# Order of the spatial-mixing steps and the set of blocks transposed off the tensor engine in the second layer's gating unit

A Trainium2 kernel in Tile, reviewed for correctness before it was run.

## The reference

~~~python
import math
import jax, jax.numpy as jnp
from jax import lax
import numpy as np
D_MODEL = 2048
BATCH = 1
SEQ = 256
DEPTH = 2
DEC_BATCH = 8
DEC_SEQ = 8
PAST_LEN = 2048
PAGE_SIZE = 128
GLA_HEADS = 4
GLA_KEY_DIM = D_MODEL // 2
GLA_VAL_DIM = D_MODEL
GLA_HEAD_K = GLA_KEY_DIM // GLA_HEADS
GLA_HEAD_V = GLA_VAL_DIM // GLA_HEADS
GLA_GATE_RANK = 16
GLA_GATE_TAU = 16.0
GLA_CHUNK = 64
GLA_IN_WIDTH = 2 * GLA_KEY_DIM + 2 * GLA_VAL_DIM + GLA_GATE_RANK
SG_WIDTH = D_MODEL
SG_GROUPS = 8
SG_GROUP_DIM = SG_WIDTH // SG_GROUPS
SG_CHUNK = 128
D_FF = 4 * D_MODEL
N_MIXERS = 2
N_GLA = (DEPTH + 1) // 2
N_SG = DEPTH // 2
DEEPNORM_ALPHA = (2.0 * DEPTH) ** 0.25
DEEPNORM_BETA = (8.0 * DEPTH) ** -0.25
LN_EPS = 1e-5
HEAD_NORM_EPS = 1e-6
kernel_name = "gla_gmlp_hybrid_deepnorm_step"
def layer_norm(x, g, b):
    xf = x.astype(jnp.float32)
    mu = jnp.mean(xf, axis=-1, keepdims=True)
    var = jnp.mean(jnp.square(xf - mu), axis=-1, keepdims=True)
    return ((xf - mu) * lax.rsqrt(var + LN_EPS) * g + b).astype(x.dtype)
def gla_chunked(q, k, v, log_a, s0):
    bsz, t, h, _ = q.shape
    dv = v.shape[-1]
    c = min(GLA_CHUNK, t)
    n = -(-t // c)
    pad = n * c - t
    def prep(a):
        a = jnp.pad(a.astype(jnp.float32), ((0, 0), (0, pad), (0, 0), (0, 0)))
        return a.reshape(bsz, n, c, h, a.shape[-1]).transpose(1, 0, 3, 2, 4)
    qc, kc, vc, gc = prep(q), prep(k), prep(v), prep(log_a)
    causal = jnp.tril(jnp.ones((c, c), dtype=bool))
    def step(s, inp):
        qi, ki, vi, gi = inp
        b = jnp.cumsum(gi, axis=-2)
        b_last = b[..., -1:, :]
        q_dec = qi * jnp.exp(b)
        k_inv = ki * jnp.exp(-b)
        k_to_end = ki * jnp.exp(b_last - b)
        scores = jnp.where(causal, jnp.einsum('bhtk,bhsk->bhts', q_dec, k_inv), 0.0)
        o = (jnp.einsum('bhtk,bhkv->bhtv', q_dec, s)
             + jnp.einsum('bhts,bhsv->bhtv', scores, vi))
        s_new = (jnp.exp(b_last[..., 0, :])[..., None] * s
                 + jnp.einsum('bhsk,bhsv->bhkv', k_to_end, vi))
        return s_new, o
    s_fin, o = lax.scan(step, s0.astype(jnp.float32), (qc, kc, vc, gc))
    o = o.transpose(1, 0, 3, 2, 4).reshape(bsz, n * c, h, dv)[:, :t]
    return o, s_fin
def gla_mixer(x, w_in, w_gate, b_gate, norm_g, w_out, s0):
    bsz, t, _ = x.shape
    proj = x @ w_in
    q, k, v, r, g_low = jnp.split(
        proj, [GLA_KEY_DIM, 2 * GLA_KEY_DIM, 2 * GLA_KEY_DIM + GLA_VAL_DIM,
               2 * GLA_KEY_DIM + 2 * GLA_VAL_DIM], axis=-1)
    q = q.reshape(bsz, t, GLA_HEADS, GLA_HEAD_K) * (GLA_HEAD_K ** -0.5)
    k = k.reshape(bsz, t, GLA_HEADS, GLA_HEAD_K)
    v = v.reshape(bsz, t, GLA_HEADS, GLA_HEAD_V)
    gate_logit = (g_low @ w_gate + b_gate).astype(jnp.float32)
    log_a = (jax.nn.log_sigmoid(gate_logit) / GLA_GATE_TAU).reshape(bsz, t, GLA_HEADS, GLA_HEAD_K)
    o, s_fin = gla_chunked(q, k, v, log_a, s0)
    o = o * lax.rsqrt(jnp.mean(jnp.square(o), axis=-1, keepdims=True) + HEAD_NORM_EPS) * norm_g
    o = o.reshape(bsz, t, GLA_VAL_DIM).astype(x.dtype) * jax.nn.silu(r)
    return o @ w_out, s_fin.astype(s0.dtype)
def sg_mixer(x, w_in, b_in, v_norm_g, v_norm_b, w_spatial, b_spatial, w_out):
    bsz, t, _ = x.shape
    z = jax.nn.gelu(x @ w_in + b_in, approximate=False)
    u, v = jnp.split(z, 2, axis=-1)
    v = layer_norm(v, v_norm_g, v_norm_b)
    n = -(-t // SG_CHUNK)
    pad = n * SG_CHUNK - t
    vp = jnp.pad(v, ((0, 0), (0, pad), (0, 0))).reshape(bsz, n, SG_CHUNK, SG_GROUPS, SG_GROUP_DIM)
    causal = jnp.tril(jnp.ones((SG_CHUNK, SG_CHUNK), dtype=bool))
    w_causal = jnp.where(causal, w_spatial, 0.0).astype(v.dtype)
    mixed = jnp.einsum('gts,bnsgd->bntgd', w_causal, vp) + b_spatial.T[:, :, None]
    mixed = mixed.reshape(bsz, n * SG_CHUNK, SG_WIDTH)[:, :t]
    return (u * mixed) @ w_out, v
def sq_relu_mlp(x, w1, w2):
    return jnp.square(jax.nn.relu(x @ w1)) @ w2
def setup_inputs(seed: int = 0) -> dict:
    key = jax.random.key(seed)
    ks = jax.random.split(key, 24)
    nrm = lambda k, shape, s: jax.random.normal(k, shape, jnp.float32) * s
    return {
        "x_prompt": nrm(ks[0], (BATCH, SEQ, D_MODEL), 1.0),
        "x_sample": nrm(ks[1], (DEC_BATCH, DEC_SEQ, D_MODEL), 1.0),
        "state_gla": nrm(ks[2], (N_GLA, DEC_BATCH, GLA_HEADS, GLA_HEAD_K, GLA_HEAD_V), 1.0),
        "gla_w_in": nrm(ks[3], (N_GLA, D_MODEL, GLA_IN_WIDTH), D_MODEL ** -0.5),
        "gla_w_gate": nrm(ks[4], (N_GLA, GLA_GATE_RANK, GLA_KEY_DIM), GLA_GATE_RANK ** -0.5),
        "gla_b_gate": nrm(ks[5], (N_GLA, GLA_KEY_DIM), 0.1),
        "gla_norm_g": 1.0 + nrm(ks[6], (N_GLA, GLA_HEADS, GLA_HEAD_V), 0.02),
        "gla_w_out": nrm(ks[7], (N_GLA, GLA_VAL_DIM, D_MODEL), GLA_VAL_DIM ** -0.5 * DEEPNORM_BETA),
        "sg_w_in": nrm(ks[8], (N_SG, D_MODEL, 2 * SG_WIDTH), D_MODEL ** -0.5),
        "sg_b_in": nrm(ks[9], (N_SG, 2 * SG_WIDTH), 0.02),
        "sg_v_norm_g": 1.0 + nrm(ks[10], (N_SG, SG_WIDTH), 0.02),
        "sg_v_norm_b": nrm(ks[11], (N_SG, SG_WIDTH), 0.02),
        "sg_w_spatial": nrm(ks[12], (N_SG, SG_GROUPS, SG_CHUNK, SG_CHUNK), SG_CHUNK ** -0.5),
        "sg_b_spatial": 1.0 + nrm(ks[13], (N_SG, SG_GROUPS, SG_CHUNK), 0.02),
        "sg_w_out": nrm(ks[14], (N_SG, SG_WIDTH, D_MODEL), SG_WIDTH ** -0.5 * DEEPNORM_BETA),
        "mlp_w1": nrm(ks[15], (DEPTH, D_MODEL, D_FF), D_MODEL ** -0.5),
        "mlp_w2": nrm(ks[16], (DEPTH, D_FF, D_MODEL), D_FF ** -0.5 * DEEPNORM_BETA),
        "ln1_g": 1.0 + nrm(ks[17], (DEPTH, D_MODEL), 0.02),
        "ln1_b": nrm(ks[18], (DEPTH, D_MODEL), 0.02),
        "ln2_g": 1.0 + nrm(ks[19], (DEPTH, D_MODEL), 0.02),
        "ln2_b": nrm(ks[20], (DEPTH, D_MODEL), 0.02),
    }
def reference(x_prompt, x_sample, state_gla, gla_w_in, gla_w_gate, gla_b_gate, gla_norm_g,
              gla_w_out, sg_w_in, sg_b_in, sg_v_norm_g, sg_v_norm_b, sg_w_spatial,
              sg_b_spatial, sg_w_out, mlp_w1, mlp_w2, ln1_g, ln1_b, ln2_g, ln2_b):
    def run(x, gla_state0):
        new_gla, new_v = [], []
        for i in range(DEPTH):
            j = i // N_MIXERS
            if i % N_MIXERS == 0:
                h, s = gla_mixer(x, gla_w_in[j], gla_w_gate[j], gla_b_gate[j], gla_norm_g[j],
                                 gla_w_out[j], gla_state0[j])
                new_gla.append(s)
            else:
                h, v_rows = sg_mixer(x, sg_w_in[j], sg_b_in[j], sg_v_norm_g[j], sg_v_norm_b[j],
                                     sg_w_spatial[j], sg_b_spatial[j], sg_w_out[j])
                new_v.append(v_rows)
            x = layer_norm(DEEPNORM_ALPHA * x + h, ln1_g[i], ln1_b[i])
            x = layer_norm(DEEPNORM_ALPHA * x + sq_relu_mlp(x, mlp_w1[i], mlp_w2[i]), ln2_g[i], ln2_b[i])
        return x, jnp.stack(new_gla), jnp.stack(new_v)
    zero_state = jnp.zeros((N_GLA, x_prompt.shape[0], GLA_HEADS, GLA_HEAD_K, GLA_HEAD_V), state_gla.dtype)
    y_prompt, new_state_gla_prompt, _ = run(x_prompt, zero_state)
    y_sample, new_state_gla_sample, new_sg_v_sample = run(x_sample, state_gla)
    return (y_prompt, y_sample, new_state_gla_prompt, new_state_gla_sample, new_sg_v_sample)
_drawn_inputs = setup_inputs
def setup_inputs(seed=0):
    import zlib
    import numpy as np
    out = dict(_drawn_inputs(seed))
    spreads = {}
    factors = {'gla_norm_g': 22.099, 'sg_v_norm_g': 8.079, 'sg_v_norm_b': 8.262, 'sg_b_spatial': 26.13}
    for name, (base, spread) in spreads.items():
        noise = np.random.default_rng([zlib.crc32(name.encode()), seed]).standard_normal(out[name].shape)
        drawn = base * np.exp(spread * noise) if base else spread * noise
        out[name] = __import__('jax').numpy.asarray(drawn.astype(out[name].dtype))
    for name, factor in factors.items():
        out[name] = (out[name] * factor).astype(out[name].dtype)
    return out
~~~

## The kernel before

This version passed the check below.

Parts that the change does not touch are left out, as marked.

~~~python
from contextlib import ExitStack
import concourse.bass as bass
import concourse.tile as tile
from concourse import mybir
from concourse._compat import with_exitstack
from concourse.masks import make_identity
F32 = mybir.dt.float32
F32R = mybir.dt.float32r
I32 = mybir.dt.int32
AF = mybir.ActivationFunctionType
ALU = mybir.AluOpType
AX = mybir.AxisListType
P = 128
D = 2048
KT = D // P
TP = 256
DB, DS = 8, 8
T = TP + DB * DS
TW = T + 2
H = 4
DK, DV = 256, 512
CH = 64
NCH = TP // CH
ALPHA = (2.0 * 2) ** 0.25
LN_EPS = 1e-5
HEAD_EPS = 1e-6
TAU = 16.0
UK = 4
UN = 256
NU = KT // UK
WARM = 9
LINE = 64
BIG = KT * T + LINE
V_BG, V_NG = 0, 8
V_L1G, V_L1B, V_L2G, V_L2B = 24, 56, 88, 120
V_SB, V_SG, V_SBB = 152, 184, 200
V_N = 216
class Ring:
    def __init__(self, pool, tag):
        self.pool, self.tag, self.gap = pool, tag, False
    def part(self, p, name):
        t = self.pool.tile([P, UK, UN], F32R, tag=p + self.tag, name=name)
        if not self.gap:
            self.pool.tile([P, LINE // 4], F32, tag="gap", name=name + "_gap", bufs=1)
# ... lines 45 to 58 left out
def step_kernel(ctx: ExitStack, tc: tile.TileContext, A):
# ... lines 60 to 64 left out
    cp = ctx.enter_context(tc.tile_pool(name="cp", bufs=1))
    big = ctx.enter_context(tc.tile_pool(name="big", bufs=1))
    wraw = ctx.enter_context(tc.tile_pool(name="wraw", bufs=3))
    wa = ctx.enter_context(tc.tile_pool(name="wa", bufs=4))
    mm = ctx.enter_context(tc.tile_pool(name="mm", bufs=4, space=bass.MemoryType.PSUM))
    gls = ExitStack()
    gl = gls.enter_context(tc.tile_pool(name="gl", bufs=4, space=bass.MemoryType.PSUM))
# ... lines 72 to 76 left out
    def mmtile(n=T):
        if mx is not None:
            banks[0] = (banks[0] + 1) % 6
        return (mx if banks[0] > 3 else mm).tile([P, n], F32, tag="mm", name=nm("mm"), padded_shape=[P, 512])
    def gltile(n=512):
        return gl.tile([P, n], F32, tag="gl", name=nm("gl"), padded_shape=[P, 512])
    vec = cp.tile([P, V_N], F32, tag="vec", name="vec")
    nc.gpsimd.dma_start(vec[:], A["vec"])
    ident = cp.tile([P, P], F32, tag="ident", name="ident")
    make_identity(nc, ident[:])
    ones = cp.tile([P, P], F32, tag="ones", name="ones")
    nc.vector.memset(ones[:], 1.0)
    ones_r = cp.tile([P, P], F32R, tag="ones_r", name="ones_r")
    nc.vector.memset(ones_r[:].bitcast(F32), 1.0)
    eps_l = cp.tile([P, 1], F32, tag="epsl", name="eps_l")
    nc.vector.memset(eps_l[:], LN_EPS)
    eps_h = cp.tile([P, 1], F32, tag="epsh", name="eps_h")
    nc.vector.memset(eps_h[:], HEAD_EPS)
    cp.tile([P, LINE - 8], F32, tag="fill", name="fill")
    def col(c):
        return vec[:, c : c + 1]
    def unit(w, row0, q, col0, ring):
        raw = wraw.tile([P, UK, UN], F32, tag="raw", name=nm("raw"))
# ... lines 100 to 102 left out
        units[0] += 1
        step = 2 if units[0] <= 2 else UK
        for k in range(0, UK, step):
            nc.sync.dma_start(raw[:, k : k + step, :], src[:, k : k + step, :])
        step = 1 if units[0] == 1 else step
        for k in range(0, UK, step):
            ks = slice(k, k + step)
            if units[0] == 1:
                before_unit(k)
# ... lines 112 to 142 left out
    def rsqrt(out, src, scale, eps, eps_t, pool):
        w = pool.tile([P, T], F32, tag="nw", name=nm("nw"), bufs=1)
        y = pool.tile([P, T], F32, tag="ny", name=nm("ny"), bufs=1)
# ... lines 146 to 152 left out
    C_Q, C_K, C_V, C_R = 0, H * DK, 2 * H * DK, 2 * H * DK + H * DV
    def bigtile(tag, dt, name, width=T):
        t = (lp if tag == "b1" else big).tile([P, BIG], dt, tag=tag, name=nm(name))
# ... lines 156 to 162 left out
    gp = gst.enter_context(tc.tile_pool(name="gp", bufs=1))
    g2 = gst.enter_context(tc.tile_pool(name="g2", bufs=2))
    g3 = gst.enter_context(tc.tile_pool(name="g3", bufs=4))
    xT = A["xT"].rearrange("(k p) t -> p k t", p=P)
    def x_in(q):
        raws = []
        for k in range(4 * q, 4 * q + 4, 2):
            raw = g3.tile([P, 2, DV], F32, tag="st", name=nm("xr"))
# ... lines 171 to 182 left out
    smask = gp.tile([P, T], F32, tag="smask", name="smask")
# ... lines 184 to 187 left out
    mf = gp.tile([P, DV], F32, tag="kip", name="mf")[:, 0 : W0 + W1]
# ... lines 189 to 192 left out
    mask_p = gp.tile([P, W0 + W1], I32, tag="maskp", name="mask_p")
    nc.vector.tensor_copy(mask_p[:], mf)
    ms2 = []
    for c in range(2):
        m = gp.tile([P, 4, DS], F32, tag=f"ms{c}", name=f"ms{c}")
# ... lines 198 to 204 left out
    mask_s = gp.tile([P, 4, DS], I32, tag="masks", name="mask_s")
    nc.vector.tensor_copy(mask_s[:], ms2[0][:])
    scp = gp.tile([P, W0 + W1], F32, tag="scp", name="scp")
    nc.gpsimd.memset(scp[:], 0.0)
    scs = gp.tile([P, 2, 32], F32, tag="scs", name="scs")
    nc.gpsimd.memset(scs[:], 0.0)
    scst = gp.tile([P, 2, P], F32R, tag="scst", name="scst")
    nc.gpsimd.memset(scst[:].bitcast(F32), 0.0)
    QW = P + DS
    qm = gp.tile([P, 2, DB * QW], F32R, tag="qm", name="qm")
    nc.gpsimd.memset(qm[:].bitcast(F32), 0.0)
    fac = gp.tile([P, 2, 9], F32, tag="fac", name="fac")
    nc.vector.memset(fac[:], 1.0)
    kz = gp.tile([P, 4, 2, 2, P], F32R, tag="kz", name="kz")
    nc.gpsimd.memset(kz[:].bitcast(F32), 0.0)
    glow = gp.tile([96, T], F32R, tag="glow", name="glow")
    wgr = gp.tile([P, 2, TP], F32, tag="sq", name="wgr")[:, 0, :].rearrange("p (k n) -> p k n", n=16)
    wg2 = gp.tile([96, H * DK], F32R, tag="wg2", name="wg2")
    def load_gates():
        nc.sync.dma_start(wgr, A["gla_w_low"])
        wgr2 = gp.tile([P, 4, DV], F32, tag="vtp", name="wgr2")[:].rearrange("p a b -> p (a b)")[:, 0 : H * DK]
# ... lines 226 to 229 left out
    def low_gate():
        wgp = []
        for i in range(2):
            t = g3.tile([P, 2, DV], F32R, tag="st", name=nm("wgp"))
# ... lines 234 to 249 left out
    SO = A["o_state_s"]
# ... lines 251 to 262 left out
    class Head:
# ... lines 264 to 266 left out
        def tiles(hd):
            hd.qd = gp.tile([P, 2, T], F32, tag="qd", name=nm("qd"))
            hd.qx = gp.tile([P, 2, 5 * CH], F32, tag="qx", name=nm("qx"))
            hd.kip = gp.tile([P, 2, TP], F32, tag="kip", name=nm("kip"))
            hd.kte = gp.tile([P, 2, T], F32, tag="kte", name=nm("kte"))
            hd.kis = gp.tile([P, 2, DB, 4, DS], F32, tag="kis", name=nm("kis"))
            hd.ktp = gp.tile([P, 2, 2, P], F32, tag="ktp", name=nm("ktp"))
            hd.va = gp.tile([P, 2, 2, 2, 2, P], F32, tag="vtp", name=nm("va"))
# ... lines 275 to 280 left out
        def gate_logits(hd):
            hd.dec = g2.tile([P, 2, NCH + DB], F32, tag="dec", name=nm("dec"))
            for kt in range(2):
                hd.eb[kt] = g2.tile([P, T], F32, tag="eb", name=nm("eb"))
                hd.ei[kt] = g2.tile([P, T], F32, tag="ei", name=nm("ei"))
# ... lines 286 to 292 left out
        def gate_sums(hd):
            for kt in range(2):
                b = g = hd.eb[kt]
                mn = hd.ei[kt]
                hd.ee[kt] = ee = g2.tile([P, T], F32, tag="ee", name=nm("ee"))
# ... lines 298 to 324 left out
        def blocks(hd, pool, tag):
            return pool.tile([P, 4, TP], F32, tag=tag, name=nm("blk"))
        def ev_k(hd, kt, ps):
# ... lines 328 to 336 left out
            kend = g2.tile([P, TP], F32, tag="vfm", name=nm("kend"), bufs=1)
            nc.vector.tensor_mul(chunks(kend[:]), chunks(kte[:, 0:TP]),
                                 fac[:, kt, 5:9].unsqueeze(2).to_broadcast([P, NCH, CH]))
            kst = g2.tile([P, DB, 4, DS], F32, tag="vst", name=nm("kst"))
# ... lines 341 to 368 left out
        def ev_v(hd, vt, ps):
# ... lines 370 to 373 left out
            vst = g2.tile([P, DB, 4, DS], F32, tag="vst", name=nm("vst"))
# ... lines 375 to 410 left out
        def project_r(hd, side):
            hd.sr = []
            def ev(n, ps):
                sr = g2.tile([P, T], F32, tag="sr", name=nm("sr"), bufs=4)
# ... lines 415 to 444 left out
        def prompt_o(hd, i):
            h = hd.h
            if i == 0:
                hd.s1 = gp.tile([P, T], F32, tag="s1", name=nm("s1"))
# ... lines 449 to 456 left out
            sq = gp.tile([P, 2, TP], F32, tag="sq", name=nm("sq"))
# ... lines 458 to 463 left out
        def prompt_state(hd, kt):
            if kt == 0:
                hd.S = g3.tile([P, 2, DV], F32, tag="st", name=nm("S"))
# ... lines 467 to 487 left out
        def load(hd, b):
            hd.st[b] = g3.tile([P, 2, DV], F32, tag="st", name=nm("st"))
# ... lines 490 to 494 left out
        def sample_step(hd, b, kt):
# ... lines 496 to 499 left out
            sth = g2.tile([P, DV], F32R, tag="sth", name=nm("sth"))
            stl = g2.tile([P, DV], F32R, tag="stl", name=nm("stl"))
# ... lines 502 to 512 left out
        def sample_o(hd):
            h, s1 = hd.h, hd.s1
            os_ = gp.tile([P, DV], F32, tag="sq", name=nm("os"))
# ... lines 516 to 523 left out
            sq = g2.tile([P, 4, DB * DS], F32, tag="vfm", name=nm("sq"), bufs=1)
# ... lines 525 to 528 left out
            hd.rs = gp.tile([P, T], F32, tag="rs", name=nm("rs"))
# ... lines 530 to 563 left out
    def second_half():
# ... lines 565 to 569 left out
        gl = ctx.enter_context(tc.tile_pool(name="gs", bufs=2, space=bass.MemoryType.PSUM))
        mx = ctx.enter_context(tc.tile_pool(name="mx", bufs=2, space=bass.MemoryType.PSUM))
        banks[0] = 3
        lp = ctx.enter_context(tc.tile_pool(name="lp", bufs=1))
        l2 = ctx.enter_context(tc.tile_pool(name="l2", bufs=2))
        wb = ctx.enter_context(tc.tile_pool(name="wb", bufs=4))
        rings.append(Ring(wb, "b"))
        wb.tile([P, LINE // 4], F32, tag="fill", name="fill_b", bufs=1)
        z = lp.tile([P, KT, T], F32, tag="z", name="z")
        lp.tile([P, 3 * LINE // 4], F32, tag="fill", name="fill_l")
        for q in range(2):
            nc.gpsimd.dma_start(z[:, 8 * q : 8 * q + 8, :], xT[:, 8 * q : 8 * q + 8, :])
    class Norm:
        def __init__(self, src, vg, vb, raw=None, last=False):
            self.src, self.vg, self.vb, self.last = src, vg, vb, last
            self.A = lp.tile([P, T], F32, tag="stA", name=nm("stA"))
            self.Q = lp.tile([P, T], F32, tag="stQ", name=nm("stQ"))
            self.c = lp.tile([P, T], F32, tag="stc", name=nm("stc"))
            self.raw = None
            if raw is not None:
                self.raw = gh, gl_ = parts(raw, "dg", TW)
            if raw is not None and not last:
                for j, v in enumerate((vg, vb)):
                    one = slice(T + j, T + j + 1)
                    full = vec[:, v : v + KT].unsqueeze(2)
                    nc.scalar.copy(gh[:, :, one], full)
                    nc.vector.tensor_sub(gl_[:, :, one], full, gh[:, :, one].bitcast(F32))
        def square(self, j):
            s = l2.tile([P, T], F32, tag="s", name=nm("s"))
            nc.scalar.activation(s[:], self.src[:, j, 0:T], AF.Square)
            return s
        def total(self, x):
            hi = l2.tile([P, T], F32R, tag="r", name=nm("hi"))
            lo = l2.tile([P, T], F32R, tag="f", name=nm("lo"))
            nc.scalar.copy(hi[:], x)
            nc.vector.tensor_sub(lo[:], x, hi[:].bitcast(F32))
            p = gltile(T)
            nc.tensor.matmul(p[:], ones_r[:], lo[:], start=True, stop=False)
            nc.tensor.matmul(p[:], ones_r[:], hi[:], start=False, stop=not self.last)
            return p
        def take(self, j):
            A_, Q_, d = self.A[:], self.Q[:], self.src[:, j, 0:T]
            s = self.square(j) if j else None
            if j == 0:
                nc.scalar.copy(A_, d)
                nc.scalar.activation(Q_, d, AF.Square)
            elif j < KT - 2 or not self.last:
                nc.vector.tensor_add(A_, A_, d)
                nc.vector.tensor_add(Q_, Q_, s[:])
            if j == KT - (3 if self.last else 1):
                self.pA, self.pQ = self.total(A_), self.total(Q_)
            if j >= KT - 2 and self.last:
                nc.tensor.matmul(self.pA[:], ones[:], d, start=False, stop=(j == KT - 1))
                nc.tensor.matmul(self.pQ[:], ones[:], s[:], start=False, stop=(j == KT - 1))
            if self.raw is not None:
                gh, gl_ = self.raw[0][:, j, 0:T], self.raw[1][:, j, 0:T]
                g = 1.0 if self.last else col(self.vg + j)
                nc.scalar.activation(gh, d, AF.Identity, scale=g)
                nc.vector.scalar_tensor_tensor(gl_, d, g, gh.bitcast(F32), op0=ALU.mult, op1=ALU.subtract)
        def add(self, j):
            h_ = KT // 2
            if j == 0:
                return
            if j == 1:
                nc.vector.tensor_add(self.A[:], self.src[:, 0, 0:T], self.src[:, 1, 0:T])
            elif j < h_ - 1:
                nc.vector.tensor_add(self.A[:], self.A[:], self.src[:, j, 0:T])
            elif j >= h_:
                self.take(j)
            else:
                a = l2.tile([P, T], F32R, tag="r", name=nm("a"))
                nc.vector.tensor_add(a[:], self.A[:], self.src[:, j, 0:T])
                p = gltile(T)
                nc.tensor.matmul(p[:], ones_r[:], a[:], start=True, stop=True)
                nc.scalar.activation(self.c[:], p[:], AF.Copy, scale=1.0 / (h_ * P))
                for i in range(h_):
                    nc.vector.tensor_sub(self.src[:, i, 0:T], self.src[:, i, 0:T], self.c[:])
                    self.take(i)
        def close(self, between=lambda: None):
            m2 = l2.tile([P, T], F32, tag="m2", name=nm("m2"), bufs=1)
            self.nd = lp.tile([P, T], F32, tag="nd", name=nm("nd"))
            self.rstd = lp.tile([P, T], F32, tag="rstd", name=nm("rstd"))
            nc.scalar.activation(m2[:], self.pA[:], AF.Square, scale=1.0 / D)
            nc.scalar.activation(self.nd[:], self.pA[:], AF.Copy, scale=-1.0 / D)
            nc.vector.scalar_tensor_tensor(m2[:], self.pQ[:], 1.0 / D, m2[:], op0=ALU.mult, op1=ALU.subtract)
            between()
            rsqrt(self.rstd[:], m2[:], 1.0, LN_EPS, eps_l, l2)
        def apply(self, j, yh=None, yl=None):
            y = self.src[:, j, 0:T]
            t = l2.tile([P, T], F32, tag="t", name=nm("t"), bufs=3)
            nc.vector.tensor_add(t[:], self.nd[:], y)
            nc.vector.scalar_tensor_tensor(t[:], t[:], col(self.vg + j), self.rstd[:], op0=ALU.mult, op1=ALU.mult)
            if yh is not None:
                nc.scalar.activation(yh[:, j, 0:T], t[:], AF.Identity, bias=col(self.vb + j))
            nc.scalar.activation(y, t[:], AF.Identity, bias=col(self.vb + j))
            if yh is not None:
                nc.vector.tensor_sub(yl[:, j, 0:T], y, yh[:, j, 0:T].bitcast(F32))
        def correct(self, ps):
            wgb = l2.tile([P, 2], F32, tag="wgb", name=nm("wgb"), bufs=4)
            nc.scalar.copy(wgb[:], ps[:, T:TW])
            t = l2.tile([P, T], F32, tag="t", name=nm("t"), bufs=3)
            nc.vector.scalar_tensor_tensor(t[:], self.nd[:], wgb[:, 0:1], ps[:, 0:T], op0=ALU.mult, op1=ALU.add)
            nc.vector.tensor_mul(t[:], t[:], self.rstd[:])
            return t, wgb[:, 1:2]
    def gemm(w, row0, col0, rh, rl, evict, quad=False, side=None, before=None, before_last=None):
        i = 0
        while i < D // UN:
            n2 = 2 if quad and i == 0 else 1
            group(w, row0, [col0 + (i + m) * UN for m in range(n2)], rh, rl,
                  lambda n, ps, i=i: evict(2 * i + n, ps), side, before=before if i == 0 else before_last if i == D // UN - 1 else None)
            i += n2
    def gemm_of(norm, out, w, col0, evict_raw, evict):
        yh, yl = parts(out, "y")
        norm.close()
        side = Side([lambda j=j: norm.apply(j, yh, yl) for j in range(KT)], 3 * NU)
        group(w, 0, (col0, col0 + UN), *norm.raw, evict_raw, side, width=TW)
        side.flush()
        for i in range(2, D // UN):
            group(w, 0, (col0 + i * UN,), yh, yl, lambda n, ps, i=i: evict(2 * i + n, ps))
        return yh, yl
    def residual_gemm(w, rh, rl, row0, scale, vg, vb, raw, quad=False, side=None, before=None, last=False):
        norm = None
        def evict(j, ps):
            nonlocal norm
            if j == 0:
                norm = Norm(z, vg, vb, raw, last)
            zj = z[:, j, :]
            if j < KT // 2:
                nc.vector.scalar_tensor_tensor(zj, zj, scale, ps[:], op0=ALU.mult, op1=ALU.add)
            else:
                nc.vector.tensor_add(zj, zj, ps[:])
            norm.add(j)
            if j == KT // 2 - 1:
                for i in range(KT // 2, KT):
                    zi = z[:, i, :]
                    nc.vector.scalar_tensor_tensor(zi, zi, scale, norm.c[:], op0=ALU.mult, op1=ALU.subtract)
        gemm(w, row0, 0, rh, rl, evict, quad, side, before)
        return norm
    def mlp(i, norm, y_in, h_in, vg, vb, raw, last=False):
        w1, w2 = A["mlp_w1"][i], A["mlp_w2"][i]
        NC_ = 4
        for c in range(NC_):
            hs = []
            def sq_relu(j, x, r):
                if not hs:
                    hs.extend(parts(h_in, "h"))
                hh, hl = hs
                f = l2.tile([P, T], F32, tag="f", name=nm("f"))
                nc.vector.scalar_tensor_tensor(f[:], x, 0.0, r[:], op0=ALU.max, op1=ALU.mult)
                nc.scalar.copy(hh[:, j, 0:T], f[:])
                nc.vector.tensor_sub(hl[:, j, 0:T], f[:], hh[:, j, 0:T].bitcast(F32))
            def evict(j, ps):
                r = l2.tile([P, T], F32, tag="r", name=nm("r"))
                nc.scalar.activation(r[:], ps[:], AF.Relu)
                sq_relu(j, ps[:], r)
            def evict_raw(j, ps):
                t, wb_ = norm.correct(ps)
                r = l2.tile([P, T], F32, tag="r", name=nm("r"))
                nc.scalar.activation(r[:], t[:], AF.Relu, bias=wb_)
                sq_relu(j, r[:], r)
            if c == 0:
                yh, yl = gemm_of(norm, y_in, w1, 0, evict_raw, evict)
            else:
                gemm(w1, 0, c * D, yh, yl, evict)
            if c < NC_ - 1:
                def evz(j, ps, s=ALPHA if c == 0 else 1.0):
                    nc.vector.scalar_tensor_tensor(z[:, j, :], z[:, j, :], s, ps[:], op0=ALU.mult, op1=ALU.add)
                gemm(w2, c * D, 0, *hs, evz)
            else:
                return residual_gemm(w2, *hs, c * D, 1.0, vg, vb, raw, last=last)
    def before(q):
        if q == NU - 1:
            second_half()
        else:
            split_o(range(UK * q, UK * (q + 1)))
    norm = residual_gemm(A["gla_w_out"], oh, ol, 0, ALPHA, V_L1G, V_L1B, "b", quad=True,
                         side=side, before=before)
    norm = mlp(0, norm, "a", "b", V_L2G, V_L2B, "a")
    nv = v = wsT = bb = wss = u_st = vb = None
    def spatial():
        nonlocal wsT, bb, wss, u_st, vb
        bs = bigtile("a1", F32, "bsp", TW).rearrange("p k t -> p (k t)")
        wsT = bs[:, 0 : 8 * P].rearrange("p (g t) -> p g t", g=8)
        bb = bs[:, 8 * P : 16 * P].rearrange("p (g t) -> p g t", g=8)
        wss = bs[:, 16 * P : 20 * P].rearrange("p (g t) -> p g t", g=8)
        u_st = bs[:, 20 * P : 20 * P + 5 * T].rearrange("p (g t) -> p g t", g=5)
        vb = bs[:, 20 * P + 5 * T : 26 * P + 5 * T].rearrange("p (j t) -> p j t", j=2)
        nc.gpsimd.dma_start(wsT, A["sg_wT"])
        nc.gpsimd.affine_select(out=wsT, in_=wsT, compare_op=ALU.is_ge, fill=0.0, base=0,
                                pattern=[[0, 8], [1, P]], channel_multiplier=-1)
        nc.gpsimd.dma_start(bb, A["sg_bs"].partition_broadcast(P))
        nc.vector.memset(wss, 0.0)
        for b in range(DB):
            nc.gpsimd.dma_start(wss[DS * b : DS * (b + 1), :, DS * b : DS * (b + 1)],
                                A["sg_wT"][0:DS, :, 0:DS])
        nc.gpsimd.affine_select(out=wss, in_=wss, compare_op=ALU.is_ge, fill=0.0, base=0,
                                pattern=[[0, 8], [1, 64]], channel_multiplier=-1)
    def put_v(j, x, bias):
        nonlocal v, nv
        if j == 0:
            v = bigtile("a0", F32, "v")
            nv = Norm(v, V_SG, V_SBB)
        vj = v[:, j, 0:T]
        nc.scalar.activation(vj, x, AF.Gelu, bias=bias)
        if j >= KT // 2:
            nc.vector.tensor_sub(vj, vj, nv.c[:])
        nv.add(j)
        if j == 3:
            spatial()
    def ev_v_raw(j, ps):
        t, wb_ = norm.correct(ps)
        bias = l2.tile([P, 1], F32, tag="bias", name=nm("bias"))
        nc.vector.tensor_add(bias[:], wb_, col(V_SB + KT + j))
        put_v(j, t[:], bias[:])
    yh, yl = gemm_of(norm, "b", A["sg_w_in"], D, ev_v_raw, lambda j, ps: put_v(j, ps[:], col(V_SB + KT + j)))
    nv.close()
    oV = A["o_vT"].rearrange("(k p) t -> p k t", p=P)
    nc.vector.memset(vb[:, :, T:], 0.0)
    vts = {}
    MOVED = (2, 6, 10, 14)
    def mix2(j0):
        for j in range(j0, j0 + 2):
            nv.apply(j)
            if j0 in MOVED:
                nc.vector.transpose(vb[:, j - j0, 0:T], v[:, j, 0:T])
        nc.gpsimd.dma_start(oV[:, j0 : j0 + 2, :], v[:, j0 : j0 + 2, TP:T])
        vts[j0] = l2.tile([P, 6, P], F32, tag="vt", name=nm("vt"))
        if j0 in MOVED:
            for q in range(4):
                gather(vts[j0][:].rearrange("p n f -> p (n f)"), vb.rearrange("p j t -> p (j t)"), q)
    def by_pe(j):
        pt = gltile(3 * P)
        nc.vector.memset(pt[64:P, 2 * P :], 0.0)
        for i in range(3):
            c = slice(i * P, min((i + 1) * P, T))
            nc.tensor.transpose(pt[0 : c.stop - c.start, i * P : (i + 1) * P], v[:, j, c], ident[:])
        nc.scalar.copy(vts[j - j % 2][:, 3 * (j % 2) : 3 * (j % 2) + 3, :], pt[:].rearrange("p (b f) -> p b f", f=P))
    def mix(j):
        g = j // 2
        if j - j % 2 not in MOVED:
            by_pe(j)
        vt = vts[j // 2 * 2][:, 3 * (j % 2) : 3 * (j % 2) + 3, :]
        pm = gltile(T)
        for blk in range(2):
            nc.tensor.matmul(pm[:, blk * P : (blk + 1) * P], vt[:, blk, :], wsT[:, g, :], start=True, stop=True)
        nc.tensor.matmul(pm[:, TP:T], vt[:, 2, :], wss[:, g, :], start=True, stop=True)
        return pm, g
    def mixed(j, pm, g):
        for blk in range(2):
            nc.vector.tensor_add(v[:, j, blk * P : (blk + 1) * P], pm[:, blk * P : (blk + 1) * P], bb[:, g, :])
        nc.vector.tensor_add(
            v[:, j, TP:T].rearrange("p (b t) -> p b t", t=DS),
            pm[:, TP:T].rearrange("p (b t) -> p b t", t=DS),
            bb[:, g : g + 1, 0:DS].to_broadcast([P, DB, DS]),
        )
    def ev_u(j, ps):
        u = u_st[:, j % 5, :]
        nc.scalar.activation(u, ps[:], AF.Gelu, bias=col(V_SB + j))
        nc.vector.tensor_mul(v[:, j, 0:T], v[:, j, 0:T], u)
    steps = []
    for step in "n0 n2 m0 m1 n4 n6 m2 m3 m4 m5 n8 n10 m6 m7 m8 m9 n12 n14 m10 m11 m12 m13 m14 m15".split():
        j = int(step[1:])
        steps.append((lambda j=j: mix2(j)) if step[0] == "n" else lambda j=j: mixed(j, *mix(j)))
    side = Side(steps, 6 * NU)
    ph, pl = yh, yl
    def split_p(ks):
        for k in ks:
            nc.scalar.copy(ph[:, k, 0:T], v[:, k, 0:T])
            nc.vector.tensor_sub(pl[:, k, 0:T], v[:, k, 0:T], ph[:, k, 0:T].bitcast(F32))
    def before_last(q):
        if q:
            split_p(range(UK * (q - 1), UK * q))
    gemm(A["sg_w_in"], 0, 0, yh, yl, ev_u, side=side, before_last=before_last)
    split_p(range(UK * (NU - 1), KT))
    norm = residual_gemm(A["sg_w_out"], ph, pl, 0, ALPHA, V_L1G + KT, V_L1B + KT, "a", quad=True)
    norm = mlp(1, norm, "b", "a", V_L2G + KT, V_L2B + KT, "b", last=True)
    on_pool = (5, 9)
    dh, dl = norm.raw
    ps = {}
    t_pool = l2.tile([P, T], F32, tag="s", name="t_pool")
    ident_r = l2.tile([P, P], F32R, tag="s", name="ident_r")
    nc.gpsimd.tensor_copy(ident_r[:], ident[:])
    def put_d(j):
        ps[j] = mmtile()
        nc.tensor.matmul(ps[j][:], ident_r[:], dl[:, j, 0:T], start=True, stop=False)
        nc.tensor.matmul(ps[j][:], ident_r[:], dh[:, j, 0:T], start=False, stop=False)
    on_pe = [j for j in range(KT) if j not in on_pool]
    nh = l2.tile([P, T], F32R, tag="r", name="nh")
    nl = l2.tile([P, T], F32R, tag="f", name="nl")
    def split_mean():
        nc.scalar.copy(nh[:], norm.nd[:])
        nc.vector.tensor_sub(nl[:], norm.nd[:], nh[:].bitcast(F32))
    norm.close(split_mean)
    for j in on_pe[:6]:
        put_d(j)
    oT = A["o_yT"].rearrange("(k p) t -> p k t", p=P)
    m_pool = l2.tile([P, T], F32, tag="vt", name="m_pool")
    nc.gpsimd.tensor_mul(m_pool[:], norm.nd[:], norm.rstd[:])
    for j in range(KT):
        y, g, b = z[:, j, :], col(norm.vg + j), col(norm.vb + j)
        if j in on_pool:
            nc.gpsimd.tensor_mul(t_pool[:], y, norm.rstd[:])
            nc.gpsimd.tensor_add(t_pool[:], t_pool[:], m_pool[:])
            nc.gpsimd.tensor_scalar(y, t_pool[:], g, b, op0=ALU.mult, op1=ALU.add)
        else:
            if j not in ps:
                put_d(j)
            t = l2.tile([P, T], F32, tag="t", name=nm("t"), bufs=3)
            nc.tensor.matmul(ps[j][:], ident_r[:], nl[:], start=False, stop=False)
            nc.tensor.matmul(ps[j][:], ident_r[:], nh[:], start=False, stop=True)
            nc.vector.scalar_tensor_tensor(t[:], ps[j][:], g, norm.rstd[:], op0=ALU.mult, op1=ALU.mult)
            nc.scalar.activation(y, t[:], AF.Identity, bias=b)
        if j < 2:
            nc.sync.dma_start(oT[:, j, :], z[:, j, :])
        elif j % 2 == 1:
            nc.sync.dma_start(oT[:, j - 1 : j + 1, :], z[:, j - 1 : j + 1, :])
def kernel(**inputs):
    import numpy as np
    import concourse.bacc as _bacc
    import concourse.tile as _tile
    from concourse.bass_utils import run_bass_kernel_spmd as _run
    I = {k: np.asarray(v) for k, v in inputs.items()}
    def cols(*vs):
        return np.concatenate([v.reshape(-1, P) for v in vs], axis=0)
    vec = cols(I["gla_b_gate"][0], I["gla_norm_g"][0], I["ln1_g"], I["ln1_b"], I["ln2_g"], I["ln2_b"],
               I["sg_b_in"][0], I["sg_v_norm_g"][0], I["sg_v_norm_b"][0])
    x = np.concatenate([I["x_prompt"].reshape(TP, D), I["x_sample"].reshape(DB * DS, D)], axis=0)
    def by_units(w):
        *n, r, c = w.shape
        w = w.reshape(*n, r // (UK * P), UK, P, c // UN, UN)
        i = len(n)
        return w.transpose(*range(i), i, i + 3, i + 2, i + 1, i + 4)
    w_in, n_in = I["gla_w_in"][0], I["gla_w_in"].shape[2] - I["gla_w_gate"].shape[1]
    arrays = {
        "vec": vec.T,
        "xT": x.T,
        "state": I["state_gla"][0],
        "gla_w_in": by_units(w_in[:, :n_in]),
        "gla_w_low": w_in[:, n_in:].reshape(KT, P, -1).transpose(1, 0, 2),
        "gla_w_gate": I["gla_w_gate"][0],
        "gla_w_out": by_units(I["gla_w_out"][0]),
        "sg_w_in": by_units(I["sg_w_in"][0]),
        "sg_wT": I["sg_w_spatial"][0].transpose(2, 0, 1),
        "sg_bs": I["sg_b_spatial"][0],
        "sg_w_out": by_units(I["sg_w_out"][0]),
        "mlp_w1": by_units(I["mlp_w1"]),
        "mlp_w2": by_units(I["mlp_w2"]),
    }
    arrays = {k: np.ascontiguousarray(a) for k, a in arrays.items()}
    outs = {
        "o_yT": (D, T),
        "o_state_p": (H, DK, DV),
        "o_state_s": (DB, H, DK, DV),
        "o_vT": (D, DB * DS),
    }
    nc = _bacc.Bacc("TRN2", target_bir_lowering=False, num_devices=1)
    A = {k: nc.dram_tensor(k, a.shape, F32, kind="ExternalInput").ap() for k, a in arrays.items()}
    A.update({k: nc.dram_tensor(k, s, F32, kind="ExternalOutput").ap() for k, s in outs.items()})
    with _tile.TileContext(nc, schedule_with_timeline_sim=True) as tc:
        step_kernel(tc, A)
    r = _run(nc, [arrays], core_ids=[0]).results[0]
    y = np.asarray(r["o_yT"]).T
    return (
        np.ascontiguousarray(y[:TP]).reshape(1, TP, D),
        np.ascontiguousarray(y[TP:]).reshape(DB, DS, D),
        np.asarray(r["o_state_p"]).reshape(1, 1, H, DK, DV),
        np.asarray(r["o_state_s"]).reshape(1, DB, H, DK, DV),
        np.ascontiguousarray(np.asarray(r["o_vT"]).T).reshape(1, DB, DS, D),
    )
~~~

## The change

The change moves one more pair of feature blocks, 8 and 9, from the tensor engine's transpose to the vector transpose followed by a gather. It also reorders the normalise (`n`) and mix (`m`) steps that run beside the `u` projection. Pairs transposed on the tensor engine are now mixed while the gathers for the moved pairs are in flight, so that gather latency hides behind ready work and the tensor engine spends less time on transposes.

~~~diff
--- before.py
+++ after.py
@@ -785,9 +785,9 @@
     nv.close()
     oV = A["o_vT"].rearrange("(k p) t -> p k t", p=P)
     nc.vector.memset(vb[:, :, T:], 0.0)
     vts = {}
-    MOVED = (2, 6, 10, 14)
+    MOVED = (2, 6, 8, 10, 14)
     def mix2(j0):
         for j in range(j0, j0 + 2):
             nv.apply(j)
             if j0 in MOVED:
@@ -826,9 +826,9 @@
         u = u_st[:, j % 5, :]
         nc.scalar.activation(u, ps[:], AF.Gelu, bias=col(V_SB + j))
         nc.vector.tensor_mul(v[:, j, 0:T], v[:, j, 0:T], u)
     steps = []
-    for step in "n0 n2 m0 m1 n4 n6 m2 m3 m4 m5 n8 n10 m6 m7 m8 m9 n12 n14 m10 m11 m12 m13 m14 m15".split():
+    for step in "n0 n2 m0 m1 n4 n6 m4 m5 m2 m3 n8 n12 m6 m7 n10 m12 m13 m8 m9 n14 m10 m11 m14 m15".split():
         j = int(step[1:])
         steps.append((lambda j=j: mix2(j)) if step[0] == "n" else lambda j=j: mixed(j, *mix(j)))
     side = Side(steps, 6 * NU)
     ph, pl = yh, yl
~~~

## The check

The check is the build for the chip, then a run in the instruction-level simulator with its race detector on. The run must end, and the outputs must be finite and agree with the reference within bounds. The ways it can end:

A. it passes
B. a data race: two accesses to the same memory (SBUF, PSUM or DRAM) that nothing orders, a PSUM bank conflict among them
C. a semaphore race: a wait that different increments can meet, or an increment or clear that is not ordered with a wait and can change what the wait sees
D. deadlock or hang: instructions wait on each other for ever, whether the build finds the cycle, the simulator stops, or the run times out
E. NaN or inf turns up in an output or on the way
F. wrong values: finite, but they differ from the reference by more than the check allows
G. a read of memory that was never written or still holds another tile's data, or an access out of bounds
H. the build refuses the kernel: no space, an operand or instruction that the hardware rules do not allow, or a check of the builder such as low-precision accumulation
I. the chip stops the program with an error

## The review, before the run

**Step list.** The new string still holds eight `n` steps and sixteen `m` steps, each once. Every `n` precedes the `m` steps of its pair (n4 before m4, n12 before m12, n8 before m8). Nothing is read before it is produced, and shapes and indices are unchanged.

**`vb`.** It is one buffer for five moved pairs. Each `nc.vector.transpose(vb[:, j - j0, 0:T], ...)` must follow the gathers of the previous pair. Tile derives that order from the accesses. The tail `vb[:, :, T:]` is cleared once and no transpose overwrites it. Safe.

**Pair 8.** It now skips `by_pe`, and both `mix2` and `mix` test the same `MOVED` tuple. Layout and numerics match the other moved pairs. Safe.

**`vt` slots (least trusted).** `vts[j0] = l2.tile([P, 6, P], F32, tag="vt", ...)` passes no `bufs`, and `l2` is opened with `bufs=2`, so there are two slots. A tile takes its slot at its first write. For a moved pair that write is the gather in its `n` step. For the others it is `nc.scalar.copy(vts[j - j % 2]...)` in the first `m` step. The slot returns after the matmuls of the pair's second `m` step.

Old order, by live tiles:
- n2 {2}, m0 {2,0}, m1 {2}, n6 {2,6}
- m3 {6}, m4 {6,4}, m5 {6}, n10 {6,10}
- m7 {10}, m8 {10,8}, m9 {10}, n14 {10,14}
- m11 {14}, m12 {14,12}, m13 {14}

It never exceeds two.

New order:
- n2 {2}, m0 {2,0}, m1 {2}, n6 {2,6}
- m4 needs {2,6,4}, which is three.

Pair 4 is not in `MOVED`, so m4's copy needs a slot while both are held. `vts[2]` is freed only by m2 and m3, and `vts[6]` only by m6 and m7. All of these now come later.

**Can the scheduler run m2 early?** m2 needs no transpose, but it writes `pm = gltile(T)`. In this phase `gltile` draws tag `gl` from pool `gs`, also with two buffers. First writes of that tag follow code order: pt4, pm4, pt5, pm5, pm2, pm3. The first write of pm4 is a matmul that reads `vts[4]`, so pm2 cannot pass it.

The cycle is: copy into `vts[4]` → slot of `vts[2]` → matmuls of m2 and m3 → pm2's turn in `gl` → pm4's first write → `vts[4]`. Even without the turn rule, pt4 and pt5 could take both PSUM slots and be held by the blocked copies. `vts[6]` cannot yield to `vts[4]` either, since its gather is earlier in code order on the same tag.

The shape recurs later. After n10 the slots hold {8,10}, and m12 needs a third before m8 and m9 release 8. The scheduler should find no ready instruction and report a deadlock at build.

**Order against `ev_u`.** `ev_u(j)` multiplies `v[:, j, 0:T]` by `u` and must follow `mixed(j)` in the code. `Side(steps, 6 * NU)` spreads 24 steps over 24 ticks. If a tick is one weight unit, group 1 ends after eight steps. The old list had m2 and m3 by then; the new one has m4 and m5. `mixed(2)` would then overwrite the product, giving finite wrong values. `Side` and `group` are not shown, so this is a second suspicion, and it would appear only if the build finished.

**Races, semaphores, space.** Tile derives the waits, and no pool grows. GpSimd and the DMAs do not touch PSUM here. The `pt` memset still covers the unwritten corner of the third block.

Chances: A 3%, B 1%, C 0.5%, D 90%, E 0.5%, F 3%, G 0.5%, H 1%, I 0.5%.
Forecast: D

## The result

The version deadlocked.

~~~text
DeadlockException: Deadlock detected!
Tile dgh_2378_17524 (needed by I-17526, InstTensorCopy from kernel.py::595) is waiting for a slot of tag 'a0' of pool 'big' (bufs=1); all of that tag's slots are held by v_2059_14991.
Tile vt_2220_16150 (needed by I-16244, InstTensorCopy from kernel.py::806) is waiting for a slot of tag 'vt' of pool 'l2' (bufs=2); all of that tag's slots are held by vt_2202_16002, vt_2226_16192.
Tile wh_2364_17402 (needed by I-17405, InstTensorCopy from kernel.py::112) is waiting for a slot of tag 'hb' of pool 'wb' (bufs=4); all of that tag's slots are held by wh_2336_17122, wh_2342_17198, wh_2352_17282, wh_2358_17342.
Tile mm_2334_17120 (needed by I-17139, InstMatmult from kernel.py::125) is waiting for a slot of tag 'mm' of pool 'mm' (bufs=4); all of that tag's slots are held by mm_2281_16659, mm_2301_16839, mm_2302_16840, mm_2333_17119.
Tile wh_2367_17432 (needed by I-17435, InstTensorCopy from kernel.py::112) is waiting for a slot of tag 'ha' of pool 'wa' (bufs=4); all of that tag's slots are held by wh_2339_17160, wh_2345_17236, wh_2355_17312, wh_2361_17372.
Tile raw_2372_17491 (needed by I-17494, InstDMACopy from kernel.py::106) is waiting for a slot of tag 'raw' of pool 'wraw' (bufs=3); all of that tag's slots are held by raw_2363_17401, raw_2366_17431, raw_2369_17461.
If the tiles on a line above must be live at the same time, raise bufs= for their tag or give some of them another tag.
  line 928, in kernel: with _tile.TileContext(nc, schedule_with_timeline_sim=True) as tc:
~~~

## The repair

A later version passed the same check. Against the failing version:

~~~diff
--- before.py
+++ after.py
@@ -780,19 +780,19 @@
         t, wb_ = norm.correct(ps)
         bias = l2.tile([P, 1], F32, tag="bias", name=nm("bias"))
         nc.vector.tensor_add(bias[:], wb_, col(V_SB + KT + j))
         put_v(j, t[:], bias[:])
     yh, yl = gemm_of(norm, "b", A["sg_w_in"], D, ev_v_raw, lambda j, ps: put_v(j, ps[:], col(V_SB + KT + j)))
     nv.close()
     oV = A["o_vT"].rearrange("(k p) t -> p k t", p=P)
     nc.vector.memset(vb[:, :, T:], 0.0)
     vts = {}
-    MOVED = (2, 6, 8, 10, 14)
+    MOVED = (2, 6, 8, 12, 14)
     def mix2(j0):
         for j in range(j0, j0 + 2):
             nv.apply(j)
             if j0 in MOVED:
                 nc.vector.transpose(vb[:, j - j0, 0:T], v[:, j, 0:T])
         nc.gpsimd.dma_start(oV[:, j0 : j0 + 2, :], v[:, j0 : j0 + 2, TP:T])
         vts[j0] = l2.tile([P, 6, P], F32, tag="vt", name=nm("vt"))
         if j0 in MOVED:
             for q in range(4):
@@ -821,19 +821,19 @@
             v[:, j, TP:T].rearrange("p (b t) -> p b t", t=DS),
             pm[:, TP:T].rearrange("p (b t) -> p b t", t=DS),
             bb[:, g : g + 1, 0:DS].to_broadcast([P, DB, DS]),
         )
     def ev_u(j, ps):
         u = u_st[:, j % 5, :]
         nc.scalar.activation(u, ps[:], AF.Gelu, bias=col(V_SB + j))
         nc.vector.tensor_mul(v[:, j, 0:T], v[:, j, 0:T], u)
     steps = []
-    for step in "n0 n2 m0 m1 n4 n6 m4 m5 m2 m3 n8 n12 m6 m7 n10 m12 m13 m8 m9 n14 m10 m11 m14 m15".split():
+    for step in "n0 n2 m0 m1 n4 n6 m2 m3 m4 m5 n8 m6 m7 n10 n12 m8 m9 m10 m11 n14 m12 m13 m14 m15".split():
         j = int(step[1:])
         steps.append((lambda j=j: mix2(j)) if step[0] == "n" else lambda j=j: mixed(j, *mix(j)))
     side = Side(steps, 6 * NU)
     ph, pl = yh, yl
     def split_p(ks):
         for k in ks:
             nc.scalar.copy(ph[:, k, 0:T], v[:, k, 0:T])
             nc.vector.tensor_sub(pl[:, k, 0:T], v[:, k, 0:T], ph[:, k, 0:T].bitcast(F32))
     def before_last(q):
~~~

## Which parts matter

Each of these was run through the same check:

- only the part of the repair at lines 789 to 789 (from `MOVED = (2, 6, 8, 10, 14)`) of the failing version: deadlocked, as before
- only the part of the repair at lines 830 to 830 (from `for step in "n0 n2 m0 m1 n4 n6 m4 m5 m2 m3 n8 n12 m6 m7 n10 m12 m13 m8`) of the failing version: passed the check

## Why

**The fault.** The new order in `for step in "n0 n2 m0 m1 n4 n6 m4 m5 m2 m3 ..."` needs three `vt` tiles at once. `vts[j0] = l2.tile([P, 6, P], F32, tag="vt", name=nm("vt"))` draws on `l2`, opened with `bufs=2`.

A slot is taken at the first write. A moved pair writes in its `n` step (the gather). Any other pair writes in its first `m` step, at line 806, `nc.scalar.copy(vts[j - j % 2]...)`. First writes in code order are therefore:
- n2: {2}
- m0: {2,0}, and m1 returns 0
- n6: {2,6}
- m4: wants {2,6,4}

**The names agree.** A weight unit takes three numbers (`raw_2363`, `wh_2364`; next `raw_2366`). An `n` step takes three, an `m` step two, or one for a moved pair. A group of the `u` projection takes two `mm`. Starting from `vt_2202` as n2:
- a unit, m0, a unit and m1 end at 2212
- the next group takes 2213 and 2214, a unit ends at 2217, and n4 ends at `vt_2220`
- a unit and n6 end at `vt_2226`

Counted on, groups 5, 6 and 8 open with 2280/2281, 2301/2302 and 2333/2334, which fits every `mm` name printed. So pair 4 waits, and the holders are pairs 2 and 6. Both were first written earlier in code, although 6's `tile()` call follows 4's.

**Why 2 is not released.** Its last readers, the matmuls of m2 and m3, come after m4 and m5. They write `pm = gltile(T)`. First writes of tag `gl` keep code order, so pm2 follows pm4, and pm4's matmul reads `vts[4]`. That closes the circle. No `gl` tile is listed as short of a slot, which fits waiting for a turn.

**The other lines of the message follow from this one.** `mixed(4)` cannot run, so `v[4]` is not multiplied and its `u_st` slice (4 % 5) stays in use. `ev_u(9)` needs the same slice, so `mm_2281` is kept. The later `mm` tile, weight units and the Norm's `dgh` (line 595, waiting on `v`) queue behind it.

**A second fault, hidden by the first.** By the count, m4 and m5 close group 2 and m2 and m3 open group 3, while group 2's results are j = 2 and 3. By the bank rotation in `mmtile`, `mm_2280` (j=8) belongs to pool `mm`. The message does not list it among the four holders, while the later `mm_2333` has a slot, so it is already free. So `ev_u(8)` had reused slice 3, and `ev_u(3)` had already multiplied `v[3]`. Yet m3 was still blocked. Hence `ev_u(3)` stands before `mixed(3)` in code, and `mixed(3)` would overwrite the product. This is derived from the message, and no run shows the values.

**The repair.** The step string decides: alone it passed, and the `MOVED` line alone still deadlocked, since m4 still met {2,6,4}. With the new string and `MOVED = (2, 6, 8, 10, 14)` the slots run:
- {2,6}, m2 and m3 free 2, {6,4}
- {6,8}, {8,10}
- {10}, {}, {14,12}

They never pass two. The string also puts each m_j no later than the end of the group that evicts j. It cures both faults and does not merely silence the check. The `MOVED` edit (10 to 12) has nothing to do with the failure.

Raising `bufs` for `vt` to 3, as the tool suggests, is not run. It would leave the second fault in place.

**Not settled.** `Side` and `group` are left out, so the tick order rests on the matching names. No run isolates the `gl` turn. The m12 place ({8,10,12}) was not reached.

## On a chip

The slot deadlock is found while the kernel is built, so no program reaches a chip. If `vt` had a third slot (not run), the step order derived above would let `mixed(2)` and `mixed(3)` overwrite finished products, which by the code gives wrong values on a chip too. No skill page is needed for either point.

## The review in hindsight

The review was right, and the deciding step was "m4 needs {2,6,4}, which is three". It listed live `vt` tiles by first write and last read for both orders, instead of by `tile()` call. It then asked whether m2 could run early and closed the circle through the `gl` order. The tool names line 806 as the waiter and two `vt` holders, as predicted.

Its aside, "Even without the turn rule, pt4 and pt5 could take both PSUM slots", describes a case that the message cannot test, since the turn rule was in force and no `gl` tile is listed as waiting. The conclusion did not rest on it.

Its second suspicion, that `mixed(2)` would overwrite the product of `ev_u(2)`, is borne out by the names and the slot holders in the message, though no run shows the values. The deadlock came first, as the review said it would.

## What to carry to other kernels

When a change reorders steps that share a tag with few slots, list the live tiles at every first write and last read. A tile whose producer moves between an early step and a late one changes its place in that list. Where three would be live on two slots, check whether the releasing reader can run ahead. First-write order on another tag, here the PSUM tag, can forbid it. Check each reordered step against its later consumer in the surrounding loop as well, because a deadlock can hide a wrong order.
